# A change to a kernel

A Trainium2 kernel in Tile. Each change is traced through the code before it is run; then its result is given, and at the end why.

## The inputs

From the reference program:

~~~python
D_MODEL = 2048
BATCH = 1
SEQ = 256
DEPTH = 1
GRID_W = 64
PLE_DIM = 256
D_ATTN = D_MODEL // 2
D_CONV = D_MODEL - D_ATTN
N_HEADS = 8
HEAD_DIM = D_ATTN // N_HEADS
N_CONV_GROUPS = 8
CONV_W = 3
WIN_ROWS_MAX = 8
WIN_COLS = 16
D_FF = 5632
RMS_EPS = 1e-6
D_IN = 3 * D_ATTN + 3 * D_CONV
kernel_name = 'hybrid_natten_shortconv_macaron_block'
_first_inputs = setup_inputs
_narrow_inputs = setup_inputs
~~~

The reference program's inputs, by name, type and shape:

~~~text
x: float32 [1, 256, 2048]
p: float32 [1, 1, 256, 256]
ffn1_norm: float32 [1, 2048]
ffn1_wg: float32 [1, 2048, 5632]
ffn1_wu: float32 [1, 2048, 5632]
ffn1_wd: float32 [1, 5632, 2048]
mix_norm: float32 [1, 2048]
w_in: float32 [1, 2048, 6144]
rpb: float32 [1, 8, 15, 31]
conv_w: float32 [1, 3, 1024]
conv_b: float32 [1, 1024]
attn_out_norm: float32 [1, 1024]
conv_out_norm: float32 [1, 1024]
w_out: float32 [1, 2048, 2048]
ffn2_norm: float32 [1, 2048]
ffn2_wg: float32 [1, 2048, 5632]
ffn2_wu: float32 [1, 2048, 5632]
ffn2_wd: float32 [1, 5632, 2048]
ple_norm: float32 [1, 2048]
ple_w_gate: float32 [1, 2048, 2048]
ple_w_proj: float32 [1, 256, 2048]
final_norm: float32 [2048]
~~~

## The kernel

This version passes the check below. Parts that the changes do not touch are left out, as marked.

~~~python
from collections import deque
from contextlib import ExitStack
from functools import partial
import concourse.bass as bass
import concourse.tile as tile
from concourse import mybir
from concourse.masks import make_identity
from concourse._compat import with_exitstack
F32 = mybir.dt.float32
F32R = mybir.dt.float32r
BF16 = mybir.dt.bfloat16
AF = mybir.ActivationFunctionType
ALU = mybir.AluOpType
AX = mybir.AxisListType
PSUM = bass.MemoryType.PSUM
P = 128
D = 2048
DFF = 5632
KT = D // P
NC = D // 512
SEQ = 256
EPS = 1e-6
SCALE = 128.0 ** -0.5
NWARM = 9
COL = dict(ffn1=0, mix=16, ffn2=32, ple=48, attn=64, conv=72, cb=80, cw=88)
NCOL = 112
@with_exitstack
def block_kernel(ctx, tc, x, xT, pT, cols, fin, bias, mask,
                 wg1, ws1, wu1, wd1, win, wout, wg2, ws2, wu2, wd2, wpg, wpp, out):
    nc = tc.nc
    cpool = ctx.enter_context(tc.tile_pool(name="const", bufs=1))
    wpool = ctx.enter_context(tc.tile_pool(name="weights", bufs=1))
    work = ctx.enter_context(tc.tile_pool(name="work", bufs=2))
    small = ctx.enter_context(tc.tile_pool(name="small", bufs=4))
    psum = ctx.enter_context(tc.tile_pool(name="psum", bufs=2, space=PSUM))
    def act(out, in_, func=AF.Copy, **kw):
        nc.scalar.activation(out=out, in_=in_, func=func, **kw)
    stt = nc.vector.scalar_tensor_tensor
    tt = nc.vector.tensor_tensor
    def f(ap):
        return ap.bitcast(F32)
    col = cpool.tile([P, NCOL], F32, name="col")
    nc.sync.dma_start(out=col, in_=cols)
    ident = cpool.tile([P, P], F32, name="ident")
    make_identity(nc, ident)
    warm = cpool.tile([P, 1], F32, name="warm")
    nc.gpsimd.memset(warm, 1.0)
    act(warm, warm, AF.Silu)
    warm2 = work.tile([P, 512], BF16, tag="junk", name="warm2", bufs=1)
    nc.vector.memset(warm2, 0.0)
    wps = psum.tile([P, 512], F32, tag="tr", name="warm_ps")
    for i in range(NWARM):
        nc.tensor.matmul(wps, lhsT=warm2[:, 0:P], rhs=warm2, start=i == 0, stop=i == NWARM - 1)
    mhalf = cpool.tile([P, 8], F32, name="mhalf")
    nc.gpsimd.memset(mhalf, -0.5)
    h = [cpool.tile([P, D], F32, name=f"h{t}") for t in range(2)]
    aTh = [cpool.tile([P, 4, SEQ], F32R, name=f"aTh{c}") for c in range(4)]
    aTl = [cpool.tile([P, 4, SEQ], F32R, name=f"aTl{c}") for c in range(4)]
    banks = dict(wide=True, unit=0, tr=0)
    def tr_ps(name):
        banks["tr"] += 1
        tag = "pb" if banks["wide"] and banks["tr"] % 2 else "tr"
        return psum.tile([P, 512], F32, tag=tag, name=name)
    def unit_ps(name):
        banks["unit"] += 1
        tag = "pa" if banks["wide"] and banks["unit"] % 2 else "mm"
        return [psum.tile([P, 512], F32, tag=tag, name=f"{name}_{t}") for t in range(2)]
    def big(j, name):
        return (work.tile([P, 4, SEQ], F32R, tag=f"gh{j}", name=name + "h", bufs=1),
                work.tile([P, 4, SEQ], F32R, tag=f"gl{j}", name=name + "l", bufs=1))
    def wk(name):
        return work.tile([P, 512], F32, tag="wk", name=name, bufs=WK)
    WK = 10
    def raw_tile(name):
        return wpool.tile([P, 1024], F32, tag="raw", name=f"raw_{name}", bufs=8)
    def fetch(src, name):
        raw = raw_tile(name)
        nc.sync.dma_start(out=raw, in_=src)
        return raw
    def split(raw, name, parts=1):
        hi = wpool.tile([P, 1024], F32R, tag="whi", name=f"whi_{name}", bufs=5)
        lo = wpool.tile([P, 1024], F32R, tag="wlo", name=f"wlo_{name}", bufs=5)
        n = 1024 // parts
        for i in range(parts):
            sl = slice(i * n, (i + 1) * n)
            act(hi[:, sl], raw[:, sl])
            tt(out=lo[:, sl], in0=raw[:, sl], in1=f(hi[:, sl]), op=ALU.subtract)
        return hi, lo
    def mm3(ps, xh, xl, wh, wl, first, last):
        nc.tensor.matmul(ps, lhsT=xh, rhs=wh, start=first, stop=False)
        nc.tensor.matmul(ps, lhsT=xh, rhs=wl, start=False, stop=False)
        nc.tensor.matmul(ps, lhsT=xl, rhs=wh, start=False, stop=last)
    queue = deque()
    def pump(n=1):
        for _ in range(min(n, len(queue))):
            queue.popleft()()
    def pieces(w, n, name, lhs, flush_at=None, starting=False, hook=None, out=None):
        ps = unit_ps(name)
        if out is not None:
            out["pg"] = ps
        ng = 4 if flush_at is not None else len(lhs)
        for g in range(ng):
            if g == flush_at:
                pump(len(queue))
            if hook is not None:
                hook(g)
            xh, xl = lhs[g]
            for s in range(2):
                nm = f"{name}_{g}_{s}"
                src = w[n, g][:, s * 1024:(s + 1) * 1024]
                if starting:
                    raw = raw_tile(nm)
                    m = 1 if g == 0 else 2
                    for i in range(0, 2, m):
                        load_xT(g, 2 * s + i, m)
                        isl = slice(i * 512, (i + m) * 512)
                        nc.sync.dma_start(out=raw[:, isl], in_=src[:, isl])
                else:
                    raw = fetch(src, nm)
                hi, lo = split(raw, nm, 2 if starting else 1)
                for j in range(2):
                    k = s * 2 + j
                    kk = g * 4 + k
                    for t in range(2):
                        tsl = slice(t * P, (t + 1) * P)
                        mm3(ps[t], xh[:, k, tsl], xl[:, k, tsl],
                            hi[:, j * 512:(j + 1) * 512], lo[:, j * 512:(j + 1) * 512],
                            kk == 0, kk == ng * 4 - 1)
                pump()
                yield
        return ps
    def unit(*a, **kw):
        g = pieces(*a, **kw)
        while True:
            try:
                next(g)
            except StopIteration as e:
                return e.value
    aT = list(zip(aTh, aTl))
    def split_ps(ps, hi, lo):
        act(hi, ps)
        tt(out=lo, in0=ps, in1=f(hi), op=ALU.subtract)
    stats = {}
    nslot = {}
    def square_stat(which, i, t, o=None, n=512):
        if o is None:
            o = i * 512
        if (which, t) not in stats:
            stats[which, t] = small.tile([P, 5], F32, tag=f"ss{t}", name=f"ss_{which}_{t}", bufs=2)
            nslot[which, t] = 0
        nslot[which, t] += 1
        junk = work.tile([P, 512], F32, tag="junk", name=f"junk_{which}_{i}_{t}", bufs=1)
        act(junk[:, 0:n], h[t][:, o:o + n], AF.Square, accum_out=stats[which, t][:, i:i + 1])
    def rstd_of(which, only=None):
        nm = f"{which}_{only}"
        tsel = (0, 1) if only is None else (only,)
        n = len(tsel)
        s = small.tile([P, n], F32, tag="sm", name=f"sm_{nm}")
        for i, t in enumerate(tsel):
            nc.vector.tensor_reduce(out=s[:, i:i + 1], in_=stats[which, t][:, 0:nslot[which, t]],
                                    op=ALU.add, axis=AX.X)
        s2 = small.tile([P, n], F32, tag="sm2", name=f"sm2_{nm}")
        nc.vector.tensor_scalar(out=s2, in0=s, scalar1=1.0 / D, scalar2=EPS,
                                op0=ALU.mult, op1=ALU.add)
        r = small.tile([P, n], F32, tag="rstd", name=f"rstd_{nm}", bufs=4)
        nc.gpsimd.tensor_tensor(out=r, in0=s2, in1=mhalf[:, 0:n], op=ALU.pow)
        return r
    def next_aT(which, c, p):
        ps = tr_ps(f"trh_{which}_{c}_{p}")
        for kk in range(2):
            k = p * 2 + kk
            for t in range(2):
                nc.tensor.transpose(ps[:, kk * 256 + t * P:kk * 256 + (t + 1) * P],
                                    h[t][:, c * 512 + k * P:c * 512 + (k + 1) * P], ident)
        for kk in range(2):
            k = p * 2 + kk
            g = col[:, COL[which] + c * 4 + k:COL[which] + c * 4 + k + 1]
            act(aTh[c][:, k, :], ps[:, kk * 256:(kk + 1) * 256], scale=g)
            stt(out=aTl[c][:, k, :], in0=ps[:, kk * 256:(kk + 1) * 256], scalar=g,
                in1=f(aTh[c][:, k, :]), op0=ALU.mult, op1=ALU.subtract)
    def finish_chunk(which, c):
        for p in range(2):
            queue.append(partial(next_aT, which, c, p))
        if which == "ffn2" and c < 2:
            queue.append(partial(factors, which, c))
        for t in range(2):
            square_stat(which, c, t)
    xraw = {}
    def load_xT(c, k0, n):
        if c not in xraw:
            xraw[c] = work.tile([P, 4, SEQ], F32, tag="y", name=f"xT_{c}", bufs=2)
        raw = xraw[c]
        nc.sync.dma_start(out=raw[:, k0:k0 + n, :],
                          in_=xT[c].rearrange("p (k s) -> p k s", k=4)[:, k0:k0 + n, :])
        for k in range(k0, k0 + n):
            g = col[:, c * 4 + k:c * 4 + k + 1]
            act(aTh[c][:, k, :], raw[:, k, :], scale=g)
            stt(out=aTl[c][:, k, :], in0=raw[:, k, :], scalar=g, in1=f(aTh[c][:, k, :]),
                op0=ALU.mult, op1=ALU.subtract)
    def load_x(g):
        if g in (1, 2):
            t = g - 1
            nc.sync.dma_start(out=h[t], in_=x[t * P:(t + 1) * P, :])
            for c in range(4):
                square_stat("ffn1", c, t)
    def transpose_pair(z, p, name):
        ps = tr_ps(f"{name}_{p}")
        for kk in range(2):
            for t in range(2):
                nc.tensor.transpose(ps[:, kk * 256 + t * P:kk * 256 + (t + 1) * P],
                                    z[t][:, (p * 2 + kk) * P:(p * 2 + kk + 1) * P], ident)
        return ps.rearrange("p (k s) -> p k s", k=2)
    def pair_major(z, p, name, dst):
        hi, lo = dst
        tp = transpose_pair(z, p, name)
        split_ps(tp, hi[:, 2 * p:2 * p + 2, :], lo[:, 2 * p:2 * p + 2, :])
    SF = []
    homes = dict(ffn1=("v", "g2", "g3", "y"), ffn2=("v", "y", "g2", "g3"))
    pairs = dict(v=("vh", "vl"), y=("y", "y"), g2=("gh2", "gl2"), g3=("gh3", "gl3"))
    def factors(nm, c, raw=None):
        if c == 0:
            del SF[:]
        tags = pairs[homes[nm][c]]
        sh, sl = [work.tile([P, 4, 2, P], F32R, tag=tags[i], name=f"{nm}s{'hl'[i]}{c}",
                            bufs=2 if tags[i] == "y" else 1) for i in range(2)]
        SF.append((sh, sl))
        a = raw_tile(f"{nm}sa{c}")
        if raw is None:
            tt(out=a, in0=f(aTh[c].rearrange("p k s -> p (k s)")),
               in1=f(aTl[c].rearrange("p k s -> p (k s)")), op=ALU.add)
        else:
            for k in range(4):
                act(a[:, k * SEQ:(k + 1) * SEQ], raw[:, k, :],
                    scale=col[:, c * 4 + k:c * 4 + k + 1])
        a = a.rearrange("p (k e t s) -> p k e t s", k=2, e=2, t=2)
        v = raw_tile(f"{nm}sv{c}").rearrange("p (i k s) -> p i k s", i=4, k=2)
        tt(out=v[:, 0], in0=a[:, :, 0, 1], in1=a[:, :, 1, 1], op=ALU.subtract)
        tt(out=v[:, 2], in0=a[:, :, 0, 1], in1=a[:, :, 0, 0], op=ALU.subtract)
        tt(out=v[:, 1], in0=a[:, :, 1, 1], in1=v[:, 2], op=ALU.subtract)
        tt(out=v[:, 3], in0=a[:, :, 1, 0], in1=v[:, 1], op=ALU.subtract)
        act(sh, v)
        tt(out=sl, in0=v, in1=f(sh), op=ALU.subtract)
    def aux(i, k):
        c, j = k // 2, k % 2
        return SF[c][0][:, i - 1, j, :], SF[c][1][:, i - 1, j, :]
    def quad(r, o, k):
        c, j = k // 2, (k % 2) * 2 + o
        return aTh[c][:, j, r * P:(r + 1) * P], aTl[c][:, j, r * P:(r + 1) * P]
    class Pair:
        def __init__(self, nm, w, i, rstd):
            self.nm, self.w, self.i, self.rstd = f"{nm}s{i}", w, i, rstd
        def mm(self, q, x, w, k):
            xh, xl = x
            mm3(self.q[q], xh, xl, w[0], w[1], k == 0, k == 7)
        def step(self, n):
            if n < 8:
                if n == 0:
                    self.q = {q: psum.tile([P, 512], F32, tag=tag, name=f"{self.nm}q{q}")
                              for q, tag in ((7, "pa"), (2, "pa"), (6, "pb"), (4, "pb"))}
                r = [fetch(self.w[self.i, n, h_], f"{self.nm}_{n}_{h_}") for h_ in range(2)]
                b12, b21, b11, b22 = [r[h_][:, j * 512:(j + 1) * 512]
                                      for h_ in range(2) for j in range(2)]
                tt(out=b12, in0=b12, in1=b22, op=ALU.add)
                tt(out=b11, in0=b12, in1=b11, op=ALU.add)
                tt(out=b22, in0=b11, in1=b21, op=ALU.add)
                u = [split(r[h_], f"{self.nm}_{n}_{h_}") for h_ in range(2)]
                for q, x, h_, j in ((7, aux(3, n), 0, 0), (2, quad(0, 1, n), 0, 1),
                                    (6, aux(2, n), 1, 0), (4, quad(1, 1, n), 1, 1)):
                    self.mm(q, x, [z[:, j * 512:(j + 1) * 512] for z in u[h_]], n)
                return
            if n == 8:
                self.q = {q: psum.tile([P, 512], F32, tag=tag, name=f"{self.nm}q{q}")
                          for q, tag in ((1, "pa"), (5, "pa"), (3, "pb"))}
            k0 = 2 * (n - 8)
            rs = [fetch(self.w[self.i, k0, 1], f"{self.nm}_{n}_0")]
            t1 = raw_tile(f"{self.nm}_{n}_t")
            nc.sync.dma_start(out=t1.rearrange("p (k c) -> p k c", k=2),
                              in_=self.w[self.i, k0:k0 + 2, 0, :, 0:512].rearrange("k p c -> p k c"))
            rs.append(fetch(self.w[self.i, k0 + 1, 1], f"{self.nm}_{n}_1"))
            us = []
            for d in range(2):
                us.append(split(rs[d], f"{self.nm}_{n}_{d}"))
                sl = slice(d * 512, (d + 1) * 512)
                tt(out=t1[:, sl], in0=t1[:, sl], in1=rs[d][:, 0:512], op=ALU.add)
            us.append(split(t1, f"{self.nm}_{n}_t"))
            for d in range(2):
                u = [[z[:, j * 512:(j + 1) * 512] for z in us[d]] for j in range(2)]
                self.mm(1, quad(0, 0, k0 + d), u[0], k0 + d)
                self.mm(3, aux(4, k0 + d), u[1], k0 + d)
            for d in range(2):
                self.mm(5, aux(1, k0 + d), [z[:, d * 512:(d + 1) * 512] for z in us[2]], k0 + d)
        def half(self):
            q = self.q
            self.c = [wk(f"{self.nm}c{i}") for i in range(4)]
            c11, c12, c21, c22 = self.c
            act(c12, q[6])
            act(c11, q[2])
            tt(out=c22, in0=q[7], in1=c12, op=ALU.add)
            tt(out=c21, in0=q[4], in1=c22, op=ALU.subtract)
        def whole(self):
            q = self.q
            c11, c12, c21, c22 = self.c
            x = wk(f"{self.nm}x")
            act(x, q[1])
            tt(out=c11, in0=c11, in1=x, op=ALU.add)
            tt(out=c21, in0=c21, in1=x, op=ALU.add)
            tt(out=x, in0=q[5], in1=x, op=ALU.subtract)
            tt(out=c22, in0=c22, in1=x, op=ALU.add)
            tt(out=c12, in0=c12, in1=x, op=ALU.add)
            tt(out=c12, in0=q[3], in1=c12, op=ALU.add)
            for i, z in enumerate(self.c):
                act(z, z, AF.Silu, scale=self.rstd[:, i // 2:i // 2 + 1])
    def swiglu(nm, nxt, wg, ws, wu, wd, first):
        pend = []
        gate = {}
        def combine(u, pr, sched):
            banks["wide"] = pr is None
            if pr is None:
                while pend:
                    pend.pop()()
                for _ in u:
                    pass
                return
            for n, cnt in enumerate(sched):
                for i in range(cnt):
                    next(u, None)
                    while pend:
                        pend.pop()()
                pr.step(n)
                if n == 7:
                    pend.append(pr.half)
                if n == 11:
                    pend.append(pr.whole)
            for _ in u:
                assert False
        def up(fc, g, j):
            pu = yield from pieces(wu, fc, f"{nm}u{fc}", aT,
                                   hook=load_x if first and fc == 0 else None)
            if fc == 0:
                gate["rstd"] = rstd_of(nm)
                for t in range(2):
                    act(g[t], gate["pg"][t], AF.Silu, scale=gate["rstd"][:, t:t + 1])
            for t in range(2):
                stt(out=g[t], in0=pu[t], scalar=gate["rstd"][:, t:t + 1], in1=g[t],
                    op0=ALU.mult, op1=ALU.mult)
            dst = big(j, f"{nm}g{fc}")
            for p in range(2):
                queue.append(partial(pair_major, g, p, f"{nm}gT{fc}", dst))
            return dst
        def down(c0, gs, last):
            for c in range(4):
                po = yield from pieces(wd[:, c0:c0 + len(gs)], c, f"{nm}d{c0}_{c}", gs)
                for t in range(2):
                    hs = h[t][:, c * 512:(c + 1) * 512]
                    stt(out=hs, in0=po[t], scalar=0.5, in1=hs, op0=ALU.mult, op1=ALU.add)
                if last:
                    finish_chunk(nxt, c)
        def opening():
            if not first:
                gate["pg"] = yield from pieces(wg, 0, f"{nm}g0", aT)
            g = [wk(f"{nm}sg0_{t}") for t in range(2)]
            dst = yield from up(0, g, 0)
            yield
            pump(len(queue))
            yield
            yield from down(0, [dst], False)
        def period(i, pr):
            gs = []
            for j in range(2):
                gs.append((yield from up(1 + 2 * i + j, [pr.c[j], pr.c[2 + j]], j)))
            yield from down(1 + 2 * i, gs, i == 4)
        if first:
            banks["wide"] = True
            for n, _ in enumerate(pieces(wg, 0, f"{nm}g0", aT, starting=True, out=gate)):
                if n % 2:
                    factors(nm, n // 2, xraw[n // 2])
            sched = [2, 2, 1, 1, 1, 1, 1, 1, 2, 2, 2, 2]
        else:
            queue.append(partial(factors, nm, 2))
            queue.append(partial(factors, nm, 3))
            sched = [4, 3, 2, 3, 2, 2, 1, 1, 2, 2, 2, 2]
        pr = Pair(nm, ws, 0, None)
        combine(opening(), pr, sched)
        pr.rstd = gate["rstd"]
        for i in range(5):
            nx = Pair(nm, ws, i + 1, gate["rstd"]) if i < 4 else None
            combine(period(i, pr), nx, [2] * 8 + [4] * 4)
            pr = nx
        banks["wide"] = True
    swiglu("ffn1", "mix", wg1, ws1, wu1, wd1, True)
    rstd = rstd_of("mix")
    def evict_scaled(ps, name):
        z = []
        for t in range(2):
            zt = wk(f"{name}_{t}")
            act(zt, ps[t], scale=rstd[:, t:t + 1])
            z.append(zt)
        return z
    def group_norm(y, gcol, j, slot, name):
        yn = [None, None]
        def normalise(t):
            ps = tr_ps(f"yt_{name}_{t}")
            ss = small.tile([P, 4], F32, tag="gs", name=f"gs_{name}_{t}")
            for g in range(4):
                gsl = slice(g * P, (g + 1) * P)
                nc.tensor.transpose(ps[:, gsl], y[:, g, t * P:(t + 1) * P], ident)
            junk = work.tile([P, 512], F32, tag="junk", name=f"gj_{name}_{t}", bufs=1)
            for g in range(4):
                gsl = slice(g * P, (g + 1) * P)
                act(junk[:, gsl], ps[:, gsl], AF.Square, accum_out=ss[:, g:g + 1])
            s2 = small.tile([P, 4], F32, tag="gs2", name=f"gs2_{name}_{t}")
            nc.vector.tensor_scalar(out=s2, in0=ss, scalar1=1.0 / 128, scalar2=EPS,
                                    op0=ALU.mult, op1=ALU.add)
            r = small.tile([P, 4], F32, tag="gr", name=f"gr_{name}_{t}")
            nc.gpsimd.tensor_tensor(out=r, in0=s2, in1=mhalf[:, 0:4], op=ALU.pow)
            yn[t] = wk(f"yn_{name}_{t}")
            tt(out=yn[t].rearrange("p (g c) -> p g c", g=4),
               in0=ps.rearrange("p (g c) -> p g c", g=4),
               in1=r.unsqueeze(2).broadcast_to([P, 4, P]), op=ALU.mult)
        def gained(p):
            if p == 0:
                mixed[slot] = big(j, f"m_{name}")
            mh, ml = mixed[slot]
            tp = transpose_pair(yn, p, f"yn_{name}")
            for i in range(2):
                k = p * 2 + i
                g = col[:, gcol + k:gcol + k + 1]
                act(mh[:, k, :], tp[:, i, :], scale=g)
                stt(out=ml[:, k, :], in0=tp[:, i, :], scalar=g, in1=f(mh[:, k, :]),
                    op0=ALU.mult, op1=ALU.subtract)
        def both():
            normalise(0)
            normalise(1)
        return [both, lambda: None, partial(gained, 0), partial(gained, 1)]
    msk = cpool.tile([P, 64], F32, name="msk")
    nc.sync.dma_start(out=msk, in_=mask)
    mixed = [None] * 4
    def head_major(z, j, name, dst):
        def step(p):
            if p == 0:
                dst.append(big(j, name))
            pair_major(z, p, f"{name}T", dst[0])
        queue.append(partial(step, 0))
        queue.append(partial(step, 1))
    def attention(c):
# ... lines 446 to 451 left out
        y = work.tile([P, 4, SEQ], F32, tag="y", name=f"ya{c}", bufs=2)
        def scores(pr, t):
            nm = f"{c}_{pr}_{t}"
            (qh, ql), (kh, kl) = qd[0], kd[0]
            bm = work.tile([P, 512], F32, tag="bm", name=f"bm_{nm}", bufs=2)
# ... lines 457 to 469 left out
            mx = small.tile([P, 2], F32, tag="mx", name=f"mx_{nm}")
            nc.vector.tensor_reduce(out=mx, in_=s.rearrange("p (a b) -> p a b", a=2),
                                    op=ALU.max, axis=AX.X, negate=True)
            z = small.tile([P, 2], F32, tag="z", name=f"z_{nm}")
# ... lines 474 to 476 left out
            rz = small.tile([P, 2], F32, tag="rz", name=f"rz_{nm}")
# ... lines 478 to 482 left out
        def probT(hd):
            pr, i = hd // 2, hd % 2
            ps = tr_ps(f"pT_{c}_{hd}")
            for kt in range(2):
                for t in range(2):
                    nc.tensor.transpose(ps[:, kt * 256 + t * P:kt * 256 + (t + 1) * P],
                                        prob[pr, t][:, i * 256 + kt * P:i * 256 + (kt + 1) * P],
                                        ident)
            ph = work.tile([P, 512], F32R, tag="ph", name=f"ph_{c}_{hd}", bufs=2)
            pl = work.tile([P, 512], F32R, tag="pl", name=f"pl_{c}_{hd}", bufs=2)
            split_ps(ps, ph, pl)
            phl[hd] = ph, pl
# ... lines 495 to 507 left out
        queue.extend(partial(scores, pr, t) for pr in range(2) for t in range(2))
        pv = unit(win, 4 + c, f"v{c}", aT)
        vh = work.tile([P, 2, 512], F32R, tag="vh", name=f"vh{c}", bufs=1)
        vl = work.tile([P, 2, 512], F32R, tag="vl", name=f"vl{c}", bufs=1)
# ... lines 512 to 521 left out
    def conv(c):
        zc = evict_scaled(unit(win, 8 + c, f"c{c}", aT), f"c{c}")
        pu = unit(win, 10 + c, f"u{c}", aT)
# ... lines 525 to 527 left out
        y = work.tile([P, 4, SEQ], F32, tag="y", name=f"yc{c}", bufs=2)
        def w(j, g):
            o = COL["cw"] + j * 8 + c * 4 + g
            return col[:, o:o + 1]
        def taps(p):
            tp = transpose_pair(zc, p, f"cu{c}")
            for i in range(2):
                g = p * 2 + i
                act(y[:, g, :], tp[:, i, :], AF.Identity, scale=w(1, g),
                    bias=col[:, COL["cb"] + c * 4 + g:COL["cb"] + c * 4 + g + 1])
                stt(out=y[:, g, 1:], in0=tp[:, i, 0:SEQ - 1], scalar=w(0, g), in1=y[:, g, 1:],
                    op0=ALU.mult, op1=ALU.add)
                stt(out=y[:, g, 0:SEQ - 1], in0=tp[:, i, 1:], scalar=w(2, g),
                    in1=y[:, g, 0:SEQ - 1], op0=ALU.mult, op1=ALU.add)
        def gate(p):
            tp = transpose_pair(zb, p, f"zb{c}")
            tt(out=y[:, 2 * p:2 * p + 2, :], in0=tp, in1=y[:, 2 * p:2 * p + 2, :], op=ALU.mult)
        queue.extend(partial(taps, p) for p in range(2))
# ... lines 546 to 553 left out
        po = unit(wout, c, f"o{c}", mixed, flush_at=3 if c == 0 else 4)
# ... lines 555 to 559 left out
    rstd = rstd_of("ple")
    praw = wk("praw").rearrange("p (k s) -> p k s", k=2)
    nc.sync.dma_start(out=praw, in_=pT.rearrange("p (k s) -> p k s", k=2))
    pTh = work.tile([P, 512], F32R, tag="ph", name="pTh", bufs=2).rearrange("p (k s) -> p k s", k=2)
    pTl = work.tile([P, 512], F32R, tag="pl", name="pTl", bufs=2).rearrange("p (k s) -> p k s", k=2)
    act(pTh, praw)
    tt(out=pTl, in0=praw, in1=f(pTh), op=ALU.subtract)
    gfin = [work.tile([P, 1024], F32, tag=f"gl{i}", name=f"gfin{i}", bufs=1) for i in range(2)]
    for i in range(2):
        nc.sync.dma_start(out=gfin[i], in_=fin[i].broadcast_to([P, 1024]))
    hgt = [work.tile([P, 1024], F32, tag=f"gh{i}", name=f"hg{i}", bufs=1) for i in range(4)]
    hg = [[hgt[t * 2 + c // 2][:, (c % 2) * 512:(c % 2 + 1) * 512] for c in range(4)]
          for t in range(2)]
    def ple_sig(t, i, n, pgate):
        s = wk(f"sig{i}_{t}")[:, 0:n]
        act(s, pgate, AF.Sigmoid, scale=rstd[:, t:t + 1])
        return s
    def ple_add(t, i, o, n, s, proj):
        tt(out=s, in0=s, in1=proj, op=ALU.mult)
        hs = h[t][:, o:o + n]
        tt(out=hs, in0=hs, in1=s, op=ALU.add)
        square_stat("fin", i, t, o, n)
    for c in range(4):
        hi, lo = split(fetch(wpp[c // 2][:, (c % 2) * 1024:(c % 2 + 1) * 1024], f"ppr{c}"), f"pp{c}")
# ... lines 584 to 589 left out
        pr = []
# ... lines 591 to 601 left out
    pg = unit_ps("pg3")
    pgb = tr_ps("pg3_b")
    late = []
    for g in range(4):
        xh, xl = aT[g]
# ... lines 607 to 626 left out
    for a, b, c_, d, kk in late:
        mm3(pg[0], a[:, 0:P], b[:, 0:P], c_, d, False, kk == 15)
    for o, dst in ((0, pg[1]), (256, pgb)):
        for a, b, c_, d, kk in late:
            mm3(dst[:, 0:256], a[:, P:], b[:, P:], c_[:, o:o + 256], d[:, o:o + 256],
                False, kk == 15)
    def finish(t):
        r = rstd_of("fin", t)
        for c in range(3):
            if c == 1:
                nc.vector.tensor_scalar_mul(hg[t][c], hg[t][c], r)
            else:
                act(hg[t][c], hg[t][c], scale=r)
            nc.sync.dma_start(out=out[t * P:(t + 1) * P, c * 512:(c + 1) * 512], in_=hg[t][c])
        stt(out=hg[t][3], in0=h[t][:, 1536:], scalar=r, in1=gfin[1][:, 512:],
            op0=ALU.mult, op1=ALU.mult)
        nc.sync.dma_start(out=out[t * P:(t + 1) * P, 1536:], in_=hg[t][3])
    ple_add(0, 3, 1536, 512, ple_sig(0, 3, 512, pg[0]), pr[0])
    sa = ple_sig(1, 3, 256, pg[1][:, 0:256])
# ... lines 646 to 650 left out
def kernel(x, p, ffn1_norm, ffn1_wg, ffn1_wu, ffn1_wd, mix_norm, w_in, rpb, conv_w, conv_b,
# ... lines 652 to 656 left out
    def tiles(w):
        w = np.asarray(w)[0]
        k, n = w.shape
        return np.ascontiguousarray(
            w.reshape(k // 512, 4, P, n // 512, 512).transpose(3, 0, 2, 1, 4)
        ).reshape(n // 512, k // 512, P, 2048)
    def quads(w):
        w = np.asarray(w)[0][:, 512:]
        return np.ascontiguousarray(
            w.reshape(8, 2, P, 5, 2, 512)[:, (0, 1, 0, 1), :, :, (1, 0, 0, 1)]
            .reshape(2, 2, 8, P, 5, 512).transpose(4, 2, 0, 3, 1, 5)).reshape(5, 8, 2, P, 1024)
    def kmajor(a):
        a = np.asarray(a)
        c = a.shape[1] // 512
        return np.ascontiguousarray(
            a.T.reshape(c, 4, P, SEQ).transpose(0, 2, 1, 3)).reshape(c, P, 4 * SEQ)
    def colv(v):
        return np.asarray(v).reshape(-1, P).T
# ... lines 675 to 688 left out
    st = np.clip(c64 - 8, 0, 48)
# ... lines 690 to 709 left out
    args = [nc.dram_tensor(f"in_{n}", a.shape, mybir.dt.from_np(a.dtype),
                           kind="ExternalInput").ap() for n, a in arrays.items()]
    args.append(nc.dram_tensor("out_0", (SEQ, D), F32, kind="ExternalOutput").ap())
# ... lines 713 to 717 left out
~~~

## The check

Each version is built for the chip and then run in the instruction-level simulator with its race detector on. The run must end, and the outputs must be finite and agree with the reference within bounds. A version can fail by a data race, a semaphore race, a deadlock, NaN or inf, wrong values, a read of memory that it has not written, or a refusal by the build. The simulator fills memory that was never written with NaN and refuses most reads of bytes that still belong to an earlier tile. Tile gives a tile its slot at its first write; tiles of one tag take their slots in the order in which the code first writes them, while other ready work may be reordered; a deadlock over slots is found when the kernel is built.

## Change 1, to the kernel above

~~~diff
--- before.py
+++ after.py
@@ -61,9 +61,9 @@
         banks["tr"] += 1
         tag = "pb" if banks["wide"] and banks["tr"] % 2 else "tr"
         return psum.tile([P, 512], F32, tag=tag, name=name)
-    def unit_ps(name):
+    def unit_ps(name, wide=True):
         banks["unit"] += 1
-        tag = "pa" if banks["wide"] and banks["unit"] % 2 else "mm"
+        tag = "pa" if wide and banks["unit"] % 2 else "mm"
         return [psum.tile([P, 512], F32, tag=tag, name=f"{name}_{t}") for t in range(2)]
     def big(j, name):
         return (work.tile([P, 4, SEQ], F32R, tag=f"gh{j}", name=name + "h", bufs=1),
@@ -71,15 +71,16 @@
     def wk(name):
         return work.tile([P, 512], F32, tag="wk", name=name, bufs=WK)
     WK = 10
+    HELD = 6
     def raw_tile(name):
-        return wpool.tile([P, 1024], F32, tag="raw", name=f"raw_{name}", bufs=8)
+        return wpool.tile([P, 1024], F32, tag="raw", name=f"raw_{name}", bufs=6)
     def fetch(src, name):
         raw = raw_tile(name)
         nc.sync.dma_start(out=raw, in_=src)
         return raw
     def split(raw, name, parts=1):
-        hi = wpool.tile([P, 1024], F32R, tag="whi", name=f"whi_{name}", bufs=5)
-        lo = wpool.tile([P, 1024], F32R, tag="wlo", name=f"wlo_{name}", bufs=5)
+        hi = wpool.tile([P, 1024], F32R, tag="whi", name=f"whi_{name}", bufs=HELD)
+        lo = wpool.tile([P, 1024], F32R, tag="wlo", name=f"wlo_{name}", bufs=HELD)
         n = 1024 // parts
         for i in range(parts):
             sl = slice(i * n, (i + 1) * n)
@@ -94,48 +95,73 @@
     def pump(n=1):
         for _ in range(min(n, len(queue))):
             queue.popleft()()
-    def pieces(w, n, name, lhs, flush_at=None, starting=False, hook=None, out=None):
+    def products(ps, x, k, w, kk, last):
+        for j in range(2):
+            for t in range(2):
+                tsl = slice(t * P, (t + 1) * P)
+                mm3(ps[t], x[0][:, k + j, tsl], x[1][:, k + j, tsl],
+                    w[0][:, j * 512:(j + 1) * 512], w[1][:, j * 512:(j + 1) * 512],
+                    kk + j == 0, kk + j == last)
+    def unit(w, n, name, lhs, flush_at=None):
         ps = unit_ps(name)
-        if out is not None:
-            out["pg"] = ps
-        ng = 4 if flush_at is not None else len(lhs)
+        ng = len(lhs)
         for g in range(ng):
             if g == flush_at:
                 pump(len(queue))
-            if hook is not None:
-                hook(g)
-            xh, xl = lhs[g]
             for s in range(2):
                 nm = f"{name}_{g}_{s}"
-                src = w[n, g][:, s * 1024:(s + 1) * 1024]
-                if starting:
-                    raw = raw_tile(nm)
-                    m = 1 if g == 0 else 2
-                    for i in range(0, 2, m):
-                        load_xT(g, 2 * s + i, m)
-                        isl = slice(i * 512, (i + m) * 512)
-                        nc.sync.dma_start(out=raw[:, isl], in_=src[:, isl])
-                else:
-                    raw = fetch(src, nm)
-                hi, lo = split(raw, nm, 2 if starting else 1)
-                for j in range(2):
-                    k = s * 2 + j
-                    kk = g * 4 + k
-                    for t in range(2):
-                        tsl = slice(t * P, (t + 1) * P)
-                        mm3(ps[t], xh[:, k, tsl], xl[:, k, tsl],
-                            hi[:, j * 512:(j + 1) * 512], lo[:, j * 512:(j + 1) * 512],
-                            kk == 0, kk == ng * 4 - 1)
+                wt = split(fetch(w[n, g][:, s * 1024:(s + 1) * 1024], nm), nm)
+                products(ps, lhs[g], 2 * s, wt, g * 4 + 2 * s, ng * 4 - 1)
                 pump()
-                yield
         return ps
-    def unit(*a, **kw):
-        g = pieces(*a, **kw)
-        while True:
-            try:
-                next(g)
-            except StopIteration as e:
-                return e.value
+    def unit_items(w, n, name, lhs, done, wide=False, early=None, late=None):
+        st = {}
+        ng = len(lhs)
+        def prep(g, s):
+            nm = f"{name}_{g}_{s}"
+            src = w[n, g][:, s * 1024:(s + 1) * 1024]
+            if early is not None:
+                out = early(g, s, nm, src)
+            else:
+                out = split(fetch(src, nm), nm)
+            if late is not None:
+                late(g, s)
+            return out
+        def run(g, s, wt):
+            if "ps" not in st:
+                banks["wide"] = wide
+                st["ps"] = unit_ps(name, wide)
+            products(st["ps"], lhs[g], 2 * s, wt, g * 4 + 2 * s, ng * 4 - 1)
+            if g == ng - 1 and s == 1:
+                done(st["ps"])
+            pump()
+        for g in range(ng):
+            for s in range(2):
+                yield 1, partial(prep, g, s), partial(run, g, s)
+    def drive(items):
+        bb = nc.cur_bb.bb
+        first = len(bb.instructions)
+        held = 0
+        todo = deque()
+        def run_one():
+            cost, data, run = todo.popleft()
+            run(data)
+            return cost
+        for cost, prep, run in items:
+            while held + cost > HELD:
+                held -= run_one()
+            todo.append((cost, prep() if prep is not None else None, run))
+            held += cost
+        while todo:
+            run_one()
+        prev = {}
+        for ins in list(bb.instructions)[first:]:
+            e = ins.engine
+            if e in prev:
+                tc.add_manual_dep(ins, prev[e], mybir.DependencyInfo(
+                    mybir.DependencyClass.NoSync, mybir.DependencyReason.DATA),
+                    reason="program order")
+            prev[e] = ins.name
     aT = list(zip(aTh, aTl))
     def split_ps(ps, hi, lo):
         act(hi, ps)
@@ -182,7 +208,8 @@
         for p in range(2):
             queue.append(partial(next_aT, which, c, p))
         if which == "ffn2" and c < 2:
-            queue.append(partial(factors, which, c))
+            for p in range(2):
+                queue.append(partial(factors, which, c, p))
         for t in range(2):
             square_stat(which, c, t)
     xraw = {}
@@ -217,29 +244,31 @@
     SF = []
     homes = dict(ffn1=("v", "g2", "g3", "y"), ffn2=("v", "y", "g2", "g3"))
     pairs = dict(v=("vh", "vl"), y=("y", "y"), g2=("gh2", "gl2"), g3=("gh3", "gl3"))
-    def factors(nm, c, raw=None):
-        if c == 0:
+    def factors(nm, c, p, raw=None):
+        if c == 0 and p == 0:
             del SF[:]
-        tags = pairs[homes[nm][c]]
-        sh, sl = [work.tile([P, 4, 2, P], F32R, tag=tags[i], name=f"{nm}s{'hl'[i]}{c}",
-                            bufs=2 if tags[i] == "y" else 1) for i in range(2)]
-        SF.append((sh, sl))
-        a = raw_tile(f"{nm}sa{c}")
+        if p == 0:
+            tags = pairs[homes[nm][c]]
+            SF.append([work.tile([P, 4, 2, P], F32R, tag=tags[i], name=f"{nm}s{'hl'[i]}{c}",
+                                 bufs=2 if tags[i] == "y" else 1) for i in range(2)])
+        sh, sl = SF[c]
+        a = wk(f"{nm}sa{c}_{p}")
+        k = 2 * p
         if raw is None:
-            tt(out=a, in0=f(aTh[c].rearrange("p k s -> p (k s)")),
-               in1=f(aTl[c].rearrange("p k s -> p (k s)")), op=ALU.add)
+            tt(out=a, in0=f(aTh[c][:, k:k + 2, :].rearrange("p k s -> p (k s)")),
+               in1=f(aTl[c][:, k:k + 2, :].rearrange("p k s -> p (k s)")), op=ALU.add)
         else:
-            for k in range(4):
-                act(a[:, k * SEQ:(k + 1) * SEQ], raw[:, k, :],
-                    scale=col[:, c * 4 + k:c * 4 + k + 1])
-        a = a.rearrange("p (k e t s) -> p k e t s", k=2, e=2, t=2)
-        v = raw_tile(f"{nm}sv{c}").rearrange("p (i k s) -> p i k s", i=4, k=2)
-        tt(out=v[:, 0], in0=a[:, :, 0, 1], in1=a[:, :, 1, 1], op=ALU.subtract)
-        tt(out=v[:, 2], in0=a[:, :, 0, 1], in1=a[:, :, 0, 0], op=ALU.subtract)
-        tt(out=v[:, 1], in0=a[:, :, 1, 1], in1=v[:, 2], op=ALU.subtract)
-        tt(out=v[:, 3], in0=a[:, :, 1, 0], in1=v[:, 1], op=ALU.subtract)
-        act(sh, v)
-        tt(out=sl, in0=v, in1=f(sh), op=ALU.subtract)
+            for i in range(2):
+                act(a[:, i * SEQ:(i + 1) * SEQ], raw[:, k + i, :],
+                    scale=col[:, c * 4 + k + i:c * 4 + k + i + 1])
+        a11, a21, a12, a22 = [a[:, i * P:(i + 1) * P] for i in range(4)]
+        v = wk(f"{nm}sv{c}_{p}").rearrange("p (i s) -> p i s", i=4)
+        tt(out=v[:, 0], in0=a21, in1=a22, op=ALU.subtract)
+        tt(out=v[:, 2], in0=a21, in1=a11, op=ALU.subtract)
+        tt(out=v[:, 1], in0=a22, in1=v[:, 2], op=ALU.subtract)
+        tt(out=v[:, 3], in0=a12, in1=v[:, 1], op=ALU.subtract)
+        act(sh[:, :, p], v)
+        tt(out=sl[:, :, p], in0=v, in1=f(sh[:, :, p]), op=ALU.subtract)
     def aux(i, k):
         c, j = k // 2, k % 2
         return SF[c][0][:, i - 1, j, :], SF[c][1][:, i - 1, j, :]
@@ -247,48 +276,57 @@
         c, j = k // 2, (k % 2) * 2 + o
         return aTh[c][:, j, r * P:(r + 1) * P], aTl[c][:, j, r * P:(r + 1) * P]
     class Pair:
-        def __init__(self, nm, w, i, rstd):
-            self.nm, self.w, self.i, self.rstd = f"{nm}s{i}", w, i, rstd
+        def __init__(self, nm, w, i, gate):
+            self.nm, self.w, self.i, self.gate = f"{nm}s{i}", w, i, gate
         def mm(self, q, x, w, k):
             xh, xl = x
             mm3(self.q[q], xh, xl, w[0], w[1], k == 0, k == 7)
-        def step(self, n):
+        def prep(self, n):
+            nm = f"{self.nm}_{n}"
+            w = self.w[self.i]
             if n < 8:
-                if n == 0:
-                    self.q = {q: psum.tile([P, 512], F32, tag=tag, name=f"{self.nm}q{q}")
-                              for q, tag in ((7, "pa"), (2, "pa"), (6, "pb"), (4, "pb"))}
-                r = [fetch(self.w[self.i, n, h_], f"{self.nm}_{n}_{h_}") for h_ in range(2)]
+                r = [fetch(w[n, h_], f"{nm}_{h_}") for h_ in range(2)]
                 b12, b21, b11, b22 = [r[h_][:, j * 512:(j + 1) * 512]
                                       for h_ in range(2) for j in range(2)]
                 tt(out=b12, in0=b12, in1=b22, op=ALU.add)
                 tt(out=b11, in0=b12, in1=b11, op=ALU.add)
                 tt(out=b22, in0=b11, in1=b21, op=ALU.add)
-                u = [split(r[h_], f"{self.nm}_{n}_{h_}") for h_ in range(2)]
+                return [split(r[h_], f"{nm}_{h_}") for h_ in range(2)]
+            k0 = 2 * (n - 8)
+            rs = [fetch(w[k0, 1], f"{nm}_0"), fetch(w[k0 + 1, 1], f"{nm}_1")]
+            t1 = raw_tile(f"{nm}_t")
+            nc.sync.dma_start(out=t1.rearrange("p (k c) -> p k c", k=2),
+                              in_=w[k0:k0 + 2, 0, :, 0:512].rearrange("k p c -> p k c"))
+            us = [split(rs[d], f"{nm}_{d}") for d in range(2)]
+            for d in range(2):
+                sl = slice(d * 512, (d + 1) * 512)
+                tt(out=t1[:, sl], in0=t1[:, sl], in1=rs[d][:, 0:512], op=ALU.add)
+            return us + [split(t1, f"{nm}_t")]
+        def run(self, n, us):
+            if n in (0, 8):
+                self.q = {q: psum.tile([P, 512], F32, tag=tag, name=f"{self.nm}q{q}")
+                          for q, tag in (((7, "pa"), (2, "pa"), (6, "pb"), (4, "pb")) if n == 0
+                                         else ((1, "pa"), (5, "pa"), (3, "pb")))}
+            def col_of(u, j):
+                return [z[:, j * 512:(j + 1) * 512] for z in u]
+            if n < 8:
                 for q, x, h_, j in ((7, aux(3, n), 0, 0), (2, quad(0, 1, n), 0, 1),
                                     (6, aux(2, n), 1, 0), (4, quad(1, 1, n), 1, 1)):
-                    self.mm(q, x, [z[:, j * 512:(j + 1) * 512] for z in u[h_]], n)
+                    self.mm(q, x, col_of(us[h_], j), n)
+                if n == 7:
+                    self.half()
                 return
-            if n == 8:
-                self.q = {q: psum.tile([P, 512], F32, tag=tag, name=f"{self.nm}q{q}")
-                          for q, tag in ((1, "pa"), (5, "pa"), (3, "pb"))}
             k0 = 2 * (n - 8)
-            rs = [fetch(self.w[self.i, k0, 1], f"{self.nm}_{n}_0")]
-            t1 = raw_tile(f"{self.nm}_{n}_t")
-            nc.sync.dma_start(out=t1.rearrange("p (k c) -> p k c", k=2),
-                              in_=self.w[self.i, k0:k0 + 2, 0, :, 0:512].rearrange("k p c -> p k c"))
-            rs.append(fetch(self.w[self.i, k0 + 1, 1], f"{self.nm}_{n}_1"))
-            us = []
             for d in range(2):
-                us.append(split(rs[d], f"{self.nm}_{n}_{d}"))
-                sl = slice(d * 512, (d + 1) * 512)
-                tt(out=t1[:, sl], in0=t1[:, sl], in1=rs[d][:, 0:512], op=ALU.add)
-            us.append(split(t1, f"{self.nm}_{n}_t"))
+                self.mm(1, quad(0, 0, k0 + d), col_of(us[d], 0), k0 + d)
+                self.mm(3, aux(4, k0 + d), col_of(us[d], 1), k0 + d)
             for d in range(2):
-                u = [[z[:, j * 512:(j + 1) * 512] for z in us[d]] for j in range(2)]
-                self.mm(1, quad(0, 0, k0 + d), u[0], k0 + d)
-                self.mm(3, aux(4, k0 + d), u[1], k0 + d)
-            for d in range(2):
-                self.mm(5, aux(1, k0 + d), [z[:, d * 512:(d + 1) * 512] for z in us[2]], k0 + d)
+                self.mm(5, aux(1, k0 + d), col_of(us[2], d), k0 + d)
+            if n == 11:
+                self.whole()
+        def items(self):
+            for n in range(12):
+                yield 2 if n < 8 else 3, partial(self.prep, n), partial(self.run, n)
         def half(self):
             q = self.q
             self.c = [wk(f"{self.nm}c{i}") for i in range(4)]
@@ -308,84 +346,109 @@
             tt(out=c22, in0=c22, in1=x, op=ALU.add)
             tt(out=c12, in0=c12, in1=x, op=ALU.add)
             tt(out=c12, in0=q[3], in1=c12, op=ALU.add)
-            for i, z in enumerate(self.c):
-                act(z, z, AF.Silu, scale=self.rstd[:, i // 2:i // 2 + 1])
+            def silu(t):
+                for z in self.c[2 * t:2 * t + 2]:
+                    act(z, z, AF.Silu, scale=self.gate["rstd"][:, t:t + 1])
+            for t in range(2):
+                queue.append(partial(silu, t))
     def swiglu(nm, nxt, wg, ws, wu, wd, first):
-        pend = []
         gate = {}
-        def combine(u, pr, sched):
-            banks["wide"] = pr is None
-            if pr is None:
-                while pend:
-                    pend.pop()()
-                for _ in u:
-                    pass
-                return
-            for n, cnt in enumerate(sched):
-                for i in range(cnt):
-                    next(u, None)
-                    while pend:
-                        pend.pop()()
-                pr.step(n)
-                if n == 7:
-                    pend.append(pr.half)
-                if n == 11:
-                    pend.append(pr.whole)
-            for _ in u:
-                assert False
-        def up(fc, g, j):
-            pu = yield from pieces(wu, fc, f"{nm}u{fc}", aT,
-                                   hook=load_x if first and fc == 0 else None)
-            if fc == 0:
-                gate["rstd"] = rstd_of(nm)
+        g0 = [wk(f"{nm}sg0_{t}") for t in range(2)]
+        def merge(u, pr, sched):
+            s_items = pr.items()
+            for cnt in sched:
+                for _ in range(cnt):
+                    yield next(u)
+                yield next(s_items)
+            assert next(u, None) is None
+        def gate0(early=None, late=None):
+            def done(ps):
+                gate["pg"] = ps
+                if not first:
+                    silu0()
+            return unit_items(wg, 0, f"{nm}g0", aT, done, wide=first, early=early, late=late)
+        def silu0():
+            gate["rstd"] = rstd_of(nm)
+            for t in range(2):
+                act(g0[t], gate["pg"][t], AF.Silu, scale=gate["rstd"][:, t:t + 1])
+        def up(fc, g, dst, wide=False, late=None):
+            def done(pu):
+                if first and fc == 0:
+                    silu0()
+                gs = g()
                 for t in range(2):
-                    act(g[t], gate["pg"][t], AF.Silu, scale=gate["rstd"][:, t:t + 1])
-            for t in range(2):
-                stt(out=g[t], in0=pu[t], scalar=gate["rstd"][:, t:t + 1], in1=g[t],
-                    op0=ALU.mult, op1=ALU.mult)
-            dst = big(j, f"{nm}g{fc}")
-            for p in range(2):
-                queue.append(partial(pair_major, g, p, f"{nm}gT{fc}", dst))
-            return dst
-        def down(c0, gs, last):
+                    stt(out=gs[t], in0=pu[t], scalar=gate["rstd"][:, t:t + 1], in1=gs[t],
+                        op0=ALU.mult, op1=ALU.mult)
+                dst.append(big(fc - 1 & 1, f"{nm}g{fc}"))
+                for p in range(2):
+                    queue.append(partial(pair_major, gs, p, f"{nm}gT{fc}", dst[-1]))
+            return unit_items(wu, fc, f"{nm}u{fc}", aT, done, wide=wide, late=late)
+        class Lazy:
+            def __init__(self, sets, n):
+                self.sets, self.n = sets, n
+            def __len__(self):
+                return self.n
+            def __getitem__(self, i):
+                return self.sets[i]
+        def down(c0, n, sets, last, wide=False):
             for c in range(4):
-                po = yield from pieces(wd[:, c0:c0 + len(gs)], c, f"{nm}d{c0}_{c}", gs)
-                for t in range(2):
-                    hs = h[t][:, c * 512:(c + 1) * 512]
-                    stt(out=hs, in0=po[t], scalar=0.5, in1=hs, op0=ALU.mult, op1=ALU.add)
-                if last:
-                    finish_chunk(nxt, c)
+                def done(po, c=c):
+                    for t in range(2):
+                        hs = h[t][:, c * 512:(c + 1) * 512]
+                        stt(out=hs, in0=po[t], scalar=0.5, in1=hs, op0=ALU.mult, op1=ALU.add)
+                    if last:
+                        finish_chunk(nxt, c)
+                yield from unit_items(wd[:, c0:c0 + n], c, f"{nm}d{c0}_{c}", Lazy(sets, n), done,
+                                      wide=wide)
+        def nothing(fn=None):
+            return 0, None, lambda _: fn() if fn is not None else None
         def opening():
-            if not first:
-                gate["pg"] = yield from pieces(wg, 0, f"{nm}g0", aT)
-            g = [wk(f"{nm}sg0_{t}") for t in range(2)]
-            dst = yield from up(0, g, 0)
-            yield
-            pump(len(queue))
-            yield
-            yield from down(0, [dst], False)
-        def period(i, pr):
-            gs = []
+            sets = []
+            if first:
+                def late(g, s):
+                    load_x(g) if s == 0 else None
+                    if g == 0:
+                        factors(nm, 3, s, xraw[3])
+                yield from up(0, lambda: g0, sets, late=late)
+            else:
+                yield from gate0()
+                yield from up(0, lambda: g0, sets)
+            yield nothing()
+            yield nothing(lambda: pump(len(queue)))
+            yield from down(0, 1, sets, False)
+        def period(i, pr, wide=False):
+            sets = []
             for j in range(2):
-                gs.append((yield from up(1 + 2 * i + j, [pr.c[j], pr.c[2 + j]], j)))
-            yield from down(1 + 2 * i, gs, i == 4)
-        if first:
-            banks["wide"] = True
-            for n, _ in enumerate(pieces(wg, 0, f"{nm}g0", aT, starting=True, out=gate)):
-                if n % 2:
-                    factors(nm, n // 2, xraw[n // 2])
-            sched = [2, 2, 1, 1, 1, 1, 1, 1, 2, 2, 2, 2]
-        else:
-            queue.append(partial(factors, nm, 2))
-            queue.append(partial(factors, nm, 3))
-            sched = [4, 3, 2, 3, 2, 2, 1, 1, 2, 2, 2, 2]
-        pr = Pair(nm, ws, 0, None)
-        combine(opening(), pr, sched)
-        pr.rstd = gate["rstd"]
-        for i in range(5):
-            nx = Pair(nm, ws, i + 1, gate["rstd"]) if i < 4 else None
-            combine(period(i, pr), nx, [2] * 8 + [4] * 4)
-            pr = nx
+                yield from up(1 + 2 * i + j, lambda j=j: [pr.c[j], pr.c[2 + j]], sets, wide)
+            yield from down(1 + 2 * i, 2, sets, i == 4, wide)
+        def early(g, s, nm_, src):
+            raw = raw_tile(nm_)
+            m = 1 if g == 0 else 2
+            for i in range(0, 2, m):
+                load_xT(g, 2 * s + i, m)
+                isl = slice(i * 512, (i + m) * 512)
+                nc.sync.dma_start(out=raw[:, isl], in_=src[:, isl])
+            out = split(raw, nm_, 2)
+            if g > 0:
+                factors(nm, g - 1, s, xraw[g - 1])
+            return out
+        def everything():
+            if first:
+                yield from gate0(early)
+                sched = [2, 2, 1, 1, 1, 1, 1, 1, 2, 2, 2, 2]
+            else:
+                for c in (2, 3):
+                    for p in range(2):
+                        queue.append(partial(factors, nm, c, p))
+                sched = [4, 3, 2, 3, 2, 2, 1, 1, 2, 2, 2, 2]
+            pr = Pair(nm, ws, 0, gate)
+            yield from merge(opening(), pr, sched)
+            for i in range(4):
+                nx = Pair(nm, ws, i + 1, gate)
+                yield from merge(period(i, pr), nx, [2] * 8 + [4] * 4)
+                pr = nx
+            yield from period(4, pr, True)
+        drive(everything())
         banks["wide"] = True
     swiglu("ffn1", "mix", wg1, ws1, wu1, wd1, True)
     rstd = rstd_of("mix")
~~~

### Trace

1. The diff, in order.
- `unit_ps` takes `wide` as an argument. The tag is "pa" when `wide` holds and the unit count is odd, else "mm".
- `raw` goes from 8 slots to 6, and `whi`/`wlo` from 5 to `HELD = 6`.
- `pieces` is replaced by `products`, a plain `unit`, `unit_items` (prep and run closures) and `drive`. `drive` prepares items ahead up to a cost of 6, then adds a manual edge from each instruction to the previous one on the same engine.
- `factors` works in halves `p`, with `wk` scratch instead of `raw` tiles. `finish_chunk` queues two halves.
- `Pair.step` becomes `prep`, `run` and `items`. `half` and `whole` are called inside `run`, and the Silu of `self.c` goes through `queue`.
- `swiglu` becomes one stream of items. `silu0` evicts the first gate.

2. Space. Tiles of [128, 1024] F32 take 4096 bytes per partition. `raw` loses 2 of them, and `whi` and `wlo` gain 1 each, so the change is 0 bytes. PSUM tags stay tr, pa, pb and mm at 2 banks each, 8 in all. No space fault arises.

3. Do the schedules match the items? For ffn1, `opening` yields 8 up, 2 empty and 8 down items, 18 in all; the list `[2, 2, 1, 1, 1, 1, 1, 1, 2, 2, 2, 2]` sums to 18. For ffn2, 8 gate items are added to give 26, and the list sums to 26. A middle period has 16 up and 16 down items, and `[2] * 8 + [4] * 4` is 32. `assert next(u, None) is None` holds.

4. Are the four blocks of `factors` the same? `a` holds k = 2p and 2p+1, each with t = 0, 1. In the old layout (k, e, t, s), `a[:, :, 0, 1]` is e=0, t=1, which is index 1 (`a21`). `a[:, :, 1, 1]` is index 3 (`a22`), `[0, 0]` is `a11`, and `[1, 0]` is index 2 (`a12`). The values agree, and `sh[:, :, p]` is [P, 4, 128], the shape of `v`.

5. Is `sl` of ffn1 chunk 3 stuck behind xT_3? Tag "y" has 2 slots: `sh3` takes xT_2's slot and `sl3` takes xT_3's. `factors(3, 0)` first writes `sl` on VectorE while `factors(3, 1)` has yet to read xT_3 on ScalarE. Between them ScalarE only has the hi split of up (0,1). That needs a `whi` slot freed by gate matmuls, whose lo splits come earlier on VectorE. ScalarE therefore reaches the read, xT_3 is released, and the `sl` write goes on. There is no cycle here.

6. Are pair Silus done before use? `whole` runs at n = 11 and queues `silu(0)` and `silu(1)`. The next period's first up pumps 7 times before its eighth run calls `done`, so both are issued by then. `gate["rstd"]` is set in `silu0`, well before n = 11. This closes.

7. Which PSUM slots does the first gate of ffn1 hold, and until when? `gate0` passes `wide=first`, which is True. `banks["unit"]` starts at 0, and the warm-up calls `psum.tile` directly, so the first `unit_ps` makes it 1. `tag = "pa" if wide and banks["unit"] % 2 else "mm"` gives "pa" for both tiles, so both pa banks belong to `pg`. For `first`, the gate's `done` only does `gate["pg"] = ps`. The readers are in `silu0`, called from `done(pu)` of `up(0)`, that is, at run U7, the eighth up item.

8. Who asks for pa before that? The stream after the gate's 8 items is U0, U1, S0, U2, U3, S1, U4, S2, U5, S3, U6, S4, U7, S5. `drive` calls the runs in that order. `Pair.run(0)` makes q7 and q2 with tag "pa", q7 being the first written. Its first matmul needs a pa slot, and both wait for the Silu reads of `pg`, traced at U7. In the old code the same inversion existed: `combine` stepped the pair after two up pieces. There Tile could put the Silu of `pg` ahead of the waiting splits on ScalarE.

9. Can it still? `drive` ends with a loop over every instruction traced in it: `tc.add_manual_dep(ins, prev[e], ...)`, reason "program order", NoSync. The edge runs from the later instruction to the earlier one, so issue on each engine is fixed in traced order. On TensorE, S0's q7 matmul precedes the matmuls of U2 to U7. Until it issues, TensorE issues nothing later.

10. Could the Silu on ScalarE be reached without TensorE passing S0? It does not depend on U7's products by data, only on `pg` and `rstd`. By the new edges, though, every ScalarE instruction traced earlier must issue first, including the `act(hi...)` of each split up to U7, since U7's prep precedes U7's run. `whi` slots: with U0 and U1 run and freed, S0 takes 2, U2 1, U3 1 and S1 2, which is 6. U4 costs 1, and `while held + cost > HELD` runs S0 first. U4's hi tile then needs the slot of one of S0's hi tiles, which is released only after S0's matmuls have read it. Those matmuls sit behind the q7 write.

11. The cycle: q7's first matmul waits for a pa slot. The pa slots wait for the Silu of `g0` on ScalarE. That Silu is ordered after U4's `act(hi)`, which waits for a `whi` slot of S0. That slot waits for S0's matmuls, the first of which is q7's. A second route closes the same loop. `rstd_of` needs row tile 1's statistics, and `load_x(2)` is traced in the late part of U4's prep, after U4's split.

12. Could the counts rescue it? Reaching U7 from S0 without S0's release would need S0, U2, U3, S1, U4, S2, U5, S3, U6, S4 and U7 held together: 2+1+1+2+1+2+1+2+1+2+1 = 16 slots, against 6. One free pa bank would be needed for q7, and `pg` holds both, as `name_0` and `name_1` share the tag. No slack exists.

13. Remaining places. In ffn2, `gate0` has `wide=False`, takes "mm", and its `done` calls `silu0` at once, so the trap is absent there. At the ffn2 start the queue should hold at most chunk 3's two transposes before the four factor halves. Lines 555 to 559 are left out, so this is not settled. The last period's wide units come after pair 4's banks are evicted, and use pa and mm in turn.

14. Weighing. Values, shapes, Silu order and the y inversion hold up. The ffn1 opening has a slot cycle that the old freedom to reorder avoided and the new per-engine program order fixes in place. It does not depend on timing, and the builder should find it. The remaining doubt is whether the manual edges bind the scheduler as they are described. The forecast is a deadlock over pa and `whi` at the first pair step of ffn1.

Verdict before the run: it deadlocks (chance of passing: 9 in 100).

### Result

The version deadlocked.

~~~text
DeadlockException: Deadlock detected!
Tile bm_0_1_0_6458 (needed by I-6459, InstDMACopy from kernel.py::520) is waiting for a slot of tag 'bm' of pool 'work' (bufs=2); all of that tag's slots are held by bm_0_0_0_6380, bm_0_0_1_6419.
Tile ffn1s0q7_494 (needed by I-498, InstMatmult from kernel.py::91) is waiting for a slot of tag 'pa' of pool 'psum' (bufs=2); all of that tag's slots are held by ffn1g0_0_235, ffn1g0_1_236.
Tile whi_ffn1u0_2_0_512 (needed by I-514, InstActivation from kernel.py::37) is waiting for a slot of tag 'whi' of pool 'weights' (bufs=6); all of that tag's slots are held by whi_ffn1s0_0_0_399, whi_ffn1s0_0_1_403, whi_ffn1s0_1_0_486, whi_ffn1s0_1_1_490, whi_ffn1u0_1_0_421, whi_ffn1u0_1_1_449.
Tile raw_ffn1u0_3_0_610 (needed by I-611, InstDMACopy from kernel.py::79) is waiting for a slot of tag 'raw' of pool 'weights' (bufs=6); all of that tag's slots are held by raw_ffn1s0_2_0_538, raw_ffn1s0_2_1_540, raw_ffn1s0_3_0_583, raw_ffn1s0_3_1_585, raw_ffn1u0_2_0_510, raw_ffn1u0_2_1_565.
If the tiles on a line above must be live at the same time, raise bufs= for their tag or give some of them another tag.
  line 776, in kernel: with tile.TileContext(nc) as tc:
~~~

## Trying a fix

Steps 7 to 11 found this. The `pa` line is ffn1s0q7 against ffn1g0_0 and ffn1g0_1; the `whi` line, ffn1u0_2_0, is step 10's wait one up group earlier. The gate can leave PSUM before S0; `mm` cannot hold it, because up(0) takes both banks.

~~~diff
--- before.py
+++ after.py
@@ -365,5 +365,9 @@
             def done(ps):
                 gate["pg"] = ps
-                if not first:
+                if first:
+                    for t in range(2):
+                        act(g0[t], ps[t])
+                    gate["pg"] = g0
+                else:
                     silu0()
             return unit_items(wg, 0, f"{nm}g0", aT, done, wide=first, early=early, late=late)
~~~

The last gate run now copies both sums into `g0`, so `pa` is free before q7 and q2, and `silu0` works in place on SBUF with the same fp32 values. `wk` holds `g0` earlier: with two factor tiles that is 4 of 10 slots. In traced order every other printed tag stays within its slots, except the `y` inversion of step 5, which resolves. The left-out lines with six `raw` slots, and faults behind the first one, are the remaining risk. Chance of passing: 84 in 100.

The patched version passed the check.

The run confirms that freeing `pa` at the gate's end removes the cycle; the left-out lines run with six `raw` slots (not run on a chip). The patch cures the fault and keeps the program order. It costs two extra ScalarE copies and holds `g0` in `wk` for longer. Calling `load_x` during the gate, so that `silu0` could run at its end, is another place, untested. The try's "one up group earlier" is wrong: `ffn1u0_2_0` is U4 itself.

## Why change 1 failed

The deciding rule is that a tile claimed before its slot's holder is released, in traced order, works only if the last use of the holder can be reached without waiting for the claimant, be it through data, through a slot or through the order on an engine. Work on the same engine that may pass the claimant is one way to meet this; work on another engine that does not depend on it, as in step 5, is another. The check's statement gives the freedom to reorder ready work, and the code's `tc.add_manual_dep(ins, prev[e], ...)` removes it on each engine. Before the change, that freedom let the Silu of the gate pass the waiting splits on ScalarE, which frees `pa` for the pair's matmuls.

On a chip. The build stops while the instructions are being ordered, so no program exists and nothing reaches a chip.

The trace in hindsight. Steps 7 to 11 decided it, and they hold. The message prints the holders that step 10 counts, with U4 as the waiting item. Step 12's sum is 16 on recount.

The result settles the doubt of step 14, whether the manual edges bind the scheduler. It also supports step 5, since U4 lies beyond the `y` inversion. Step 13 on the ffn2 queue rested on left-out lines. The deadlock does not test it, but the patched version keeps that code and passes.

To carry over. When a change pins program order on each engine, check every tile whose slot is freed by an instruction traced later than the tile's next claimant; the unpinned schedule may have worked only by passing the blocked instruction.
